# A change to a kernel

A Trainium2 kernel in raw Bass for eight cores. Each change is traced through the code before it is run; then its result is given, and at the end why.

## The inputs

From the reference program:

~~~python
D_MODEL = 1024
BATCH = 8
SEQ = 2048
DEPTH = 2
DEC_BATCH = 128
DEC_SEQ = 1
PAST_LEN = 16384
PAGE_SIZE = 128
N_META = 16
N_MIXERS = 2
N_POOL_LAYERS = (DEPTH + 1) // 2
N_RET_LAYERS = DEPTH // 2
POOL_WINDOWS = (2, 4, 8, 16)
POOL_GROUPS = len(POOL_WINDOWS)
POOL_GROUP_DIM = D_MODEL // POOL_GROUPS
POOL_BUF = max(POOL_WINDOWS) - 1
RET_HEADS = 4
RET_KDIM = D_MODEL // RET_HEADS
RET_VDIM = 2 * D_MODEL // RET_HEADS
RET_CHUNK = 128
ROPE_BASE = 10000.0
D_FF_RAW = -(-8 * D_MODEL // 3)
D_FF = -(-D_FF_RAW // 256) * 256
EPS = 1e-6
kernel_name = 'pool_retention_hybrid_step'
def setup_inputs(seed: int = 0) -> dict:
    key = jax.random.key(seed)
    ks = jax.random.split(key, 18)
    f32 = jnp.float32
    nrm = lambda k, shape, s: jax.random.normal(k, shape, f32) * s
    return {
        'x_prompt': nrm(ks[0], (BATCH, SEQ, D_MODEL), 1.0),
        'x_sample': nrm(ks[1], (DEC_BATCH, DEC_SEQ, D_MODEL), 1.0),
        'state_pool': nrm(ks[2], (N_POOL_LAYERS, DEC_BATCH, POOL_BUF, D_MODEL), 1.0),
        'state_ret': nrm(ks[3], (N_RET_LAYERS, DEC_BATCH, RET_HEADS, RET_KDIM, RET_VDIM), 0.1),
        'meta_tokens': nrm(ks[4], (N_META, D_MODEL), 1.0),
        'norm_mix': 1.0 + nrm(ks[5], (DEPTH, D_MODEL), 0.02),
        'norm_ffn': 1.0 + nrm(ks[6], (DEPTH, D_MODEL), 0.02),
        'norm_final': 1.0 + nrm(ks[7], (D_MODEL,), 0.02),
        'w_pool': nrm(ks[8], (N_POOL_LAYERS, POOL_GROUPS, POOL_GROUP_DIM, POOL_GROUP_DIM), POOL_GROUP_DIM ** -0.5),
        'pool_scale': 1.0 + nrm(ks[9], (N_POOL_LAYERS, D_MODEL), 0.02),
        'w_ret_in': nrm(ks[10], (N_RET_LAYERS, D_MODEL, 6 * D_MODEL), D_MODEL ** -0.5),
        'ret_gn_w': 1.0 + nrm(ks[11], (N_RET_LAYERS, 2 * D_MODEL), 0.02),
        'ret_gn_b': nrm(ks[12], (N_RET_LAYERS, 2 * D_MODEL), 0.02),
        'w_ret_out': nrm(ks[13], (N_RET_LAYERS, 2 * D_MODEL, D_MODEL), (2 * D_MODEL) ** -0.5),
        'w_ffn_gate': nrm(ks[14], (DEPTH, D_MODEL, D_FF), D_MODEL ** -0.5),
        'w_ffn_up': nrm(ks[15], (DEPTH, D_MODEL, D_FF), D_MODEL ** -0.5),
        'w_ffn_down': nrm(ks[16], (DEPTH, D_FF, D_MODEL), D_FF ** -0.5),
    }
~~~

## The kernel

This version passes the check below. Parts that the changes do not touch are left out, as marked.

~~~python
import contextlib
import ml_dtypes
import numpy as np
import concourse.bass as bass
import concourse.mybir as mybir
from concourse.bass_utils import run_bass_kernel_spmd
F32 = mybir.dt.float32
BF16 = mybir.dt.bfloat16
ACT = mybir.ActivationFunctionType
ALU = mybir.AluOpType
ENGS = ('pe', 'act', 'dve', 'pool', 'sp')
NCORES = 8
EPS = 1e-6
WINS = (2, 4, 8, 16)
class Op:
    __slots__ = ('eng', 'fn', 'deps', 'signal', 'sem', 'sigval', 'is_dma', 'idx', 'gidx', 'known', 'waits', 'rawdeps', 't')
    def __init__(self, eng, fn):
        self.eng = eng
        self.fn = fn
        self.deps = set()
        self.rawdeps = set()
        self.signal = False
        self.sem = None
# ... lines 24 to 36 left out
    dims.sort(key=lambda d: -d[0])
# ... lines 38 to 47 left out
class Prog:
    def __init__(self, nc, stack, quad_tensors=()):
# ... lines 50 to 53 left out
        self.sems = {e: stack.enter_context(nc.semaphore("s_" + e)) for e in ENGS if e != 'sp'}
# ... lines 55 to 59 left out
        self.free = {e: 0.0 for e in ENGS}
        self.dma_free = {'sp': 0.0, 'pool': 0.0}
    def _keys(self, ap):
        if isinstance(ap, str):
            return [(ap, 0, 1)]
        name = ap.tensor.name
        iv = _intervals(ap)
        if name in self.psum:
            return [((name, b), 0, 1) for b in sorted({x // 2048 for lo, hi in iv for x in (lo, hi - 1)})]
        if name in self.quad:
            row = ap.ap[0][0]
            p0 = ap.offset // row
            return [((name, q), lo, hi) for q in range(p0 // 32, (p0 + ap.ap[0][1] - 1) // 32 + 1) for lo, hi in iv]
        return [(name, lo, hi) for lo, hi in iv]
    def _touch(self, key, lo, hi, op, write):
        segs = self.segs.get(key)
        if segs is None:
# ... lines 77 to 112 left out
        self.segs[key] = out
    def _touch_psum(self, key, op, write):
        st = self.segs.get(key)
        if st is None:
# ... lines 117 to 129 left out
    def _mk(self, eng, fn, ins, outs, is_dma=False, cost=None, nbytes=0):
# ... lines 131 to 176 left out
        self.free[o.eng] = t + cost
        o.t = t + cost + late
    def op(self, eng, fn, ins=(), outs=(), cost=None):
        return self._mk(eng, fn, ins, outs, cost=cost)
    def dma(self, eng, pairs, ins=(), outs=(), sem=None, is_out=False, transpose=False):
        ent = self.dma_sems.get(sem)
        if ent is None:
            s = self.stack.enter_context(self.nc.semaphore("d%d" % len(self.dma_sems)))
            ent = self.dma_sems[sem] = [s, 0]
        s = ent[0]
        def fn(h, pairs=pairs, s=s):
            for (o_ap, i_ap) in pairs:
                (h.dma_start_transpose if transpose else h.dma_start)(out=o_ap, in_=i_ap).then_inc(s, 16)
            return None
        nbytes = sum(int(np.prod([d[1] for d in i_ap.ap])) * mybir.dt.size(i_ap.dtype) for _, i_ap in pairs)
        o = self._mk(eng, fn, ins, outs, is_dma=True, nbytes=nbytes)
        ent[1] += 16 * len(pairs)
        o.sem = s
        o.sigval = ent[1]
        if is_out:
            self.out_dmas.append(o)
        return o
    def finish(self):
        o = Op('sp', lambda h: None)
        o.deps = set(self.out_dmas)
        o.idx = len(self.ops['sp'])
        o.gidx = len(self.all)
        self.ops['sp'].append(o)
        self.all.append(o)
    def _resolve(self):
        cur = {e: {} for e in ENGS}
        for o in self.all:
            K = cur[o.eng]
            need = []
            for d in sorted(o.deps, key=lambda x: -x.gidx):
# ... lines 212 to 218 left out
                K = dict(K)
# ... lines 220 to 228 left out
    def emit(self):
# ... lines 230 to 238 left out
        def run(e, h):
            for o in self.ops[e]:
                best = {}
                for d in o.waits:
                    if best.get(id(d.sem), (0, None))[0] < d.sigval:
                        best[id(d.sem)] = (d.sigval, d.sem)
                for v, sem in best.values():
                    h.wait_ge(sem, v)
                ins = o.fn(h)
                if (not o.is_dma) and o.signal:
                    ins.then_inc(o.sem, 1)
        with nc.Block() as block:
            @block.tensor
            def _(h):
                run('pe', h)
            @block.scalar
            def _(h):
                run('act', h)
            @block.vector
            def _(h):
                run('dve', h)
            @block.gpsimd
            def _(h):
                run('pool', h)
            @block.sync
            def _(h):
                run('sp', h)
class Side:
    def __init__(self, prog):
        self.p = prog
        self.tasks = []
        self.busy = False
    def _when(self, x):
        if isinstance(x, Op):
            return x.t + 0.1
        if isinstance(x, tuple):
            return x[0].t - x[1]
        return self.p.free['pe'] + (x or 0.0)
    def add(self, gen, delay=0.0, front=False):
        ent = [self._when(delay), gen]
        if front:
            self.tasks.insert(0, ent)
        else:
            self.tasks.append(ent)
        return ent
    def poll(self):
        if self.busy:
            return
        self.busy = True
        for ent in list(self.tasks):
            if ent in self.tasks and ent[0] <= self.p.free['pe']:
                try:
                    ent[0] = self._when(next(ent[1]))
                except StopIteration:
                    self.tasks.remove(ent)
        self.busy = False
    def drain(self, ent):
        self.until(lambda: ent not in self.tasks)
    def until(self, cond):
        while not cond():
            nxt = min(e[0] for e in self.tasks)
            self.p.free['pe'] = max(self.p.free['pe'], nxt)
            self.poll()
NXA, NXB = 1056, 1040
TS = 128
OFF_S, OFF_M = 1024, 1040
C_NM0, C_NM1, C_NF0, C_NF1, C_NFIN, C_PS, C_GNW, C_GNB = 0, 8, 16, 24, 32, 40, 48, 64
C_VS, C_V8, C_GE, C_GES, C_NH, C_ID = 80, 112, 116, 148, 149, 157
C_D16 = NCF1 = C_ID + 128
C_AW = C_D16 + 256
C_BSP = C_AW + 128
NCF = C_BSP + 4 * 47
B_ID, B_ONE, B_CAU, B_BAND = 0, 128, 256, 384
B_SEAM = B_BAND + 4 * 143
NCB = B_SEAM + 4 * 15
def _gammas():
    return np.log(np.float32(1.0) - np.float32(2.0) ** (-5.0 - np.arange(4, dtype=np.float32))).astype(np.float32)
def _split(n, k):
    q, r = divmod(n, k)
    out, c = [], 0
    for i in range(k):
        w = q + (1 if i < r else 0)
        out.append((c, w))
        c += w
    return out
def build_program():
    nc = bass.Bass("TRN2", target_bir_lowering=False)
    def DI(name, shape):
        return nc.dram_tensor(name, list(shape), F32, kind="ExternalInput").ap()
    def DO(name, shape):
        return nc.dram_tensor(name, list(shape), F32, kind="ExternalOutput").ap()
    xTb = DI("xTb", [1024, 1024])
    xtok = DI("xtok", [2, 1024, 1024])
    xsp = DI("xsp", [2, 32, 1024])
    csd = DI("cs", [2, 128, NXA + 1024])
    cfd = DI("cf", [128, NCF])
    cbd = nc.dram_tensor("cb", [128, NCB], BF16, kind="ExternalInput").ap()
    gbd = DI("gb", [32, 1024])
    sp_prev = DI("sp_prev", [240, 1024])
# ... lines 338 to 352 left out
    sscr = nc.dram_tensor("sscr", [4, 128, 1024], F32, kind="Internal").ap()
    c_gu = nc.dram_tensor("c_gu", [2, 22, 128, 2048], BF16, kind="Internal").ap()
    c_d = nc.dram_tensor("c_d", [2, 2, 8, 128, 1408], BF16, kind="Internal").ap()
    vscr = nc.dram_tensor("vscr", [16, 4, 512], BF16, kind="Internal").ap()
# ... lines 357 to 359 left out
    with st:
        P = Prog(nc, st)
        sd = Side(P)
        def SB(name, shape, dt):
            return st.enter_context(nc.sbuf_tensor(name, list(shape), dt))
        def PS(name, shape):
            P.psum.add(name)
            return st.enter_context(nc.psum_tensor(name, list(shape), F32))
        hA = SB("hA", [128, 8, NXA], F32)
        hB = SB("hB", [128, 8, NXB], F32)
        xn = SB("xn", [128, 8, NXA], BF16)
        NW = 7
        W = [SB("w%d" % i, [128, 2048], BF16) for i in range(NW)]
        cs = SB("cs_sb", [128, 2, NXA], F32)
        U = SB("U", [128, 22592], BF16)
        FB = [SB("fb%d" % i, [128, 1024], F32) for i in range(3)]
# ... lines 376 to 388 left out
        on = [onT[:, i, :] for i in range(3)]
# ... lines 390 to 392 left out
        cf = SB("cf_sb", [128, NCF], F32)
        cb = SB("cb_sb", [128, NCB], BF16)
# ... lines 395 to 403 left out
        causal = cb[:, B_CAU:B_CAU + 128]
        def uview(off, k, n):
            return U[:, off:off + k * n].rearrange("p (k n) -> p k n", k=k)
        Q = [uview(0, 2, NXA), uview(2112, 2, NXA)]
        K = uview(4224, 2, NXA)
        G = [uview(10496, 4, NXB), uview(6336, 4, NXB)]
        V = uview(14656, 9, 512)
        PMt = uview(19264, 8, 128)
        KD = uview(20288, 9, 256)
        def kd(hf, h, t, k=1):
            if hf == 0 or h % 2 == 0:
                return KD[:, t:t + k, :]
            return (snb, snb2)[t // 4][:].rearrange("p a (b d) -> p (a b) d", d=256)[:, t % 4:t % 4 + k, :]
        HID = uview(10496, 11, NXA)
        PX = U[:, 0:2048].bitcast(F32)
        XNT = [U[:, 2048 + i * 1024:3072 + i * 1024] for i in range(5)]
        hBf = hB[:].rearrange("p k n -> p (k n)")
        WPF = hBf[:, 0:2048]
        WPS = hBf[:, 2048:3072].bitcast(BF16)
        PRV = hBf[:, 3072:5120].rearrange("p (k n) -> p k n", k=2)
        XT = [FB[0][:], FB[1][:], FB[2][:], U[:, 20480:22528].bitcast(F32), hBf[:, 5120:6144], hBf[:, 6144:7168],
              cs[:, 0, 0:1024], cs[:, 1, 0:1024]]
        XNA = [U[:, i * 1024:(i + 1) * 1024] for i in range(8)]
        XSA = U[:, 8192:10240].bitcast(F32)
        XRAW = U[:, 16384:18432].bitcast(F32)
        XGB = U[:, 18432:20480].bitcast(F32)
        XSB = snb2[:].rearrange("p a b -> p (a b)")
        DFA = [[on[0], on[1]], [snb[:, 0, :], snb[:, 1, :]]]
        XSN = U[:, 7168:9216].bitcast(F32)
        DF = uview(9216, 2, 512)
        SQB = uview(0, 8, 1024)
        def mm(out, lhsT, rhs, start, stop, skip=False, cost=None):
            n = rhs.free_size() * (4 if rhs.dtype == F32 else 1)
            return P.op('pe', lambda h: h.matmul(out, lhsT=lhsT, rhs=rhs, start=start, stop=stop, skip_group_check=skip),
                        ins=[lhsT, rhs], outs=[out], cost=max(n, 128) / 2400.0 + 0.003 if cost is None else cost)
        def xpose(out, in_, idn, start):
            return P.op('pe', lambda h: h.matmul(out, lhsT=in_, rhs=idn, start=start, stop=False, is_transpose=True,
                                                 skip_group_check=True), ins=[in_, idn], outs=[out], cost=0.06)
        def tr(out, in_, idn):
            return P.op('pe', lambda h: h.transpose(out, in_, idn), ins=[in_, idn], outs=[out], cost=0.056)
        def act(out, in_, func, scale=1.0, bias=None, accum=None):
            ins = [in_] + [a for a in (scale, bias) if a is not None and not isinstance(a, float)]
            kw = {}
            if bias is not None:
                kw['bias'] = bias
            if accum is not None:
                kw['accum_out'] = accum
            return P.op('act', lambda h: h.activation(out=out, in_=in_, func=func, scale=scale, **kw), ins=ins,
                        outs=[out] + ([accum] if accum is not None else []))
        def acopy(out, in_):
            return P.op('act', lambda h: h.copy(out=out, in_=in_), ins=[in_], outs=[out])
        def tt(out, a, b, op, eng='dve'):
            return P.op(eng, lambda h: h.tensor_tensor(out=out, in0=a, in1=b, op=op), ins=[a, b], outs=[out])
        def ts(out, a, s1, s2, op0, op1, eng='dve'):
            ins = [a] + [s for s in (s1, s2) if s is not None and not isinstance(s, float)]
            return P.op(eng, lambda h: h.tensor_scalar(out=out, in0=a, scalar1=s1, scalar2=s2, op0=op0, op1=op1),
                        ins=ins, outs=[out])
        def stto(out, a, s, b, op0, op1):
            ins = [a, b] + ([] if isinstance(s, float) else [s])
            return P.op('dve', lambda h: h.scalar_tensor_tensor(out=out, in0=a, scalar=s, in1=b, op0=op0, op1=op1),
                        ins=ins, outs=[out])
        def copy(out, in_, eng):
            return P.op(eng, lambda h: h.tensor_copy(out=out, in_=in_), ins=[in_], outs=[out])
        def load(out, in_, sem, eng='sp', ins=()):
            return P.dma(eng, [(out, in_)], ins=list(ins), outs=[out], sem=sem)
        def xpose_dma(out, in_, sem):
            return P.dma('sp', [(out, in_)], ins=[in_], outs=[out], sem=sem, transpose=True)
        def store(out, in_, sem, eng='sp', outs=()):
            return P.dma(eng, [(out, in_)], ins=[in_], outs=list(outs), sem=sem, is_out=True)
        ring = {'b': psM, 'i': 0}
        held = []
        def room(k):
            while sum(b not in held for b in ring['b']) < k:
                yield 0.3
        taken = {}
        def idle_since(b):
            k = P._keys(b[:])[0][0]
            st = P.segs.get(k)
            assert st is None or st[0].eng != 'pe' or not st[1]
            return max(st[0].t if st else 0.0, P.free['pe']), taken.get(k, 0)
        def bank(hold=False):
            sd.poll()
            b = min((x for x in ring['b'] if x not in held), key=idle_since)
            ring['i'] += 1
            taken[P._keys(b[:])[0][0]] = ring['i']
            if hold:
                held.append(b)
            return b
        VG = (3,)
        wl = []
        wkeep, wkept, wcast = {}, {}, []
        NCAST = 24
        def plan_ffn(l, first):
            for i in range(38):
                fh, k = divmod(i, 19)
                src = w_gu[l, fh * 11 + k] if k < 11 else w_d[l, fh, k - 11]
                kept = c_gu[l, fh * 11 + k] if k < 11 else c_d[l, fh, k - 11]
                key = 'wc%d_%d' % (l, i)
                if l == 0 and i > 4 and first:
                    wkeep[len(wl)] = (kept, key)
                elif l == 0 and i > 4 or l == 1 and i < NCAST:
                    wkept[len(wl)] = key
                    if first:
                        wcast.append((src, kept, key))
                    src = kept
                wl.append(src)
        def plan_ret():
            for h in range(4):
                wl.append(w_qk[h, 0])
                wl.append(w_qk[h, 1])
                for w in (w_v, w_g) if h in VG else (w_g, w_v):
                    wl.append(w[h, 0])
                    wl.append(w[h, 1])
                for i in range(2):
                    for k in ((2, 3) if h == 3 else (h - 1,) if h else ()):
                        wl.append(w_o[k, i])
# ... lines 520 to 527 left out
        def cast_gen(pace):
            t0 = P.free['pe']
            for i, (src, dst, key) in enumerate(wcast):
                n = src.shape[-1]
                b = hBf[:, 1024 * (i % 8):1024 * (i % 8) + 1024].bitcast(BF16)[:, 0:n]
                yield P.dma('pool', [(b, src)], outs=[b], sem=('wa', i % 8))
                P.dma('sp', [(dst, b)], ins=[b], outs=[key], sem=('wb', i % 8))
                made.add(key)
                yield max(0.0, t0 + pace * (i + 1) - P.free['pe'])
            copy(hB[:, :, 1024:1040], hA[:, :, 1024:1040], 'pool')
            xload(hB, xTb, 0, 512, 0)
            xload(hB, xTb, 512, 512, 1)
        wst = {'issued': 0, 'cur': 0, 'free': list(range(NW)), 'slot': {}}
        def wpump(most=1 << 30):
            while wst['free'] and wst['issued'] < min(len(wl), most):
                j = wst['issued']
                s = wst['free'].pop(0)
                wst['slot'][j] = s
                n = wl[j].shape[-1]
                assert j not in wkept or wkept[j] in made
                P.dma('pool', [(W[s][:, 0:n], wl[j])], ins=[wkept[j]] if j in wkept else [], outs=[W[s][:, 0:n]], sem=('w', s))
                wst['issued'] += 1
        def wget():
            wpump()
            j = wst['cur']
            assert j in wst['slot'], j
            wst['cur'] += 1
            if j in wkeep:
                dst, key = wkeep[j]
                made.add(key)
                src = W[wst['slot'][j]][:, 0:dst.shape[-1]]
                P.dma('sp', [(dst, src)], ins=[src], outs=[key], sem=('wc', wst['slot'][j]))
            return j, W[wst['slot'][j]]
        def wfree(j):
            wst['free'].append(wst['slot'][j])
            wpump()
        P.op('pool', lambda h: h.memset(rs4[0][:], 1.0), outs=[rs4[0][:]])
        P.op('pool', lambda h: h.tensor_tensor(out=rs4[0][:], in0=rs4[0][:], in1=rs4[0][:], op=ALU.pow), ins=[rs4[0][:]], outs=[rs4[0][:]])
        load(XT[0], xtok[0, 0:128, :], ('px', 0))
        load(cf[:, 0:NCF1], cfd[:, 0:NCF1], 'cf')
        load(XT[1], xtok[0, 128:256, :], ('px', 1))
        load(XRAW[0:32, :], xsp[0], 'xraw')
        load(cb[:], cbd[:, :], 'cb')
        load(XT[2], xtok[0, 256:384, :], ('px', 2))
        for g in range(4):
            load(WPF[:, g * 512:g * 512 + 512], wpool_d[:, g * 512:g * 512 + 512], ('wpf', g))
        for i in range(3, 8):
            load(XT[i], xtok[0, i * 128:(i + 1) * 128, :], ('px', i))
        load(cf[:, NCF1:NCF], cfd[:, NCF1:NCF], 'cf2')
        load(PRV[:, 0, :], sp_prev[0:128, :], 'prv0')
        load(PRV[0:112, 1, :], sp_prev[128:240, :], 'prv1')
        load(XGB[0:32, :], gbd[:, :], 'xgb')
        sqlast = [None]
        def square(h, sq, m, c0, n):
            sqlast[0] = act(sq[:, m, c0:c0 + n], h[:, m, c0:c0 + n], ACT.Square)
            return sqlast[0]
        nrm = {'i': 0}
        def rsq(dst, src, eps, n, k, eng='dve'):
            ts(dst, src, eps, None, ALU.add, ALU.bypass, eng)
            return P.op('pool', lambda h: h.tensor_tensor(out=dst, in0=dst, in1=cf[0:n, C_NH:C_NH + k], op=ALU.pow),
                        ins=[dst, cf[0:n, C_NH:C_NH + k]], outs=[dst], cost=0.4 + 0.18 * k)
        xpend = []
        handoff = []
        def xn_norm(h, sq, wcol, c0, n, **kw):
            xpend.append((c0, c0 + n, sd.add(norm_gen(h, sq, wcol, c0, n, after=sqlast[0], **kw), front=True)))
            handoff.append(xpend[-1])
        def need(c0, n):
            for e in list(xpend):
                if e[0] < c0 + n and e[1] > c0:
                    sd.drain(e[2])
                    xpend.remove(e)
                    if e in handoff:
                        handoff.remove(e)
        def norm_stat(r, sq, c0, n):
            pb = bank()
            tl = [(o, min(128, n - o)) for o in range(0, n, 128)]
            for i, (o, w) in enumerate(tl):
                for c in range(8):
                    mm(pb[0:w, i:i + 1], sq[:, c, c0 + o:c0 + o + w], onesb[:, 0:1], c == 0, c == 7)
            return rsq(r[:, 0:len(tl)], pb[:, 0:len(tl)], 1024.0 * EPS, 128, len(tl))
        def norm_gen(h, sq, wcol, c0, n, after=None, final=None, stat=None, pause=None):
# ... lines 609 to 631 left out
            held.remove(pb)
        def rstat(src, n, junk, k):
            q = ssq[k % 9]
            act(junk, src, ACT.Square, accum=q[0:n, 0:1])
            return q[0:n, 1:2], rsq(q[0:n, 1:2], q[0:n, 0:1], 1024.0 * EPS, n, 1, 'pool')
        PSB = U[:, 10240:12288].bitcast(F32)
        def scale_bc():
            for i in range(2):
                pb = bank()
                for c in range(4):
                    col = cf[:, C_PS + 4 * i + c:C_PS + 4 * i + c + 1]
                    tr(pb[:, c * 128:(c + 1) * 128], col.to_broadcast([128, 128]), cf[:, C_ID:C_ID + 128])
                copy(PSB[:, i * 512:(i + 1) * 512], pb[:], 'dve')
        def scale_wpool(g):
            o = g * 512
            tt(WPS[:, o:o + 512].rearrange("p (k n) -> p k n", k=2), WPF[:, o:o + 512].rearrange("p (k n) -> p k n", k=2),
               PSB[:, g * 256:(g + 1) * 256].unsqueeze(1).to_broadcast([128, 2, 256]), ALU.mult, 'pool')
        def stat_a(i):
            if i == 8:
                r = rstat(XRAW[0:32, :], 32, XSB[0:32, :], 8)[0]
                def scale():
                    ts(XSA[0:32, :], XRAW[0:32, :], r, 32.0, ALU.mult, ALU.mult)
                    copy(XSB[0:32, :], XSA[0:32, :], 'dve')
            else:
                r = rstat(XT[i], 128, XNA[i], i)[0]
                def scale():
                    ts(XNA[i], XT[i], r, 32.0, ALU.mult, ALU.mult, 'dve' if i < 3 else 'pool')
            return scale
        def pool_a(s0, T, special, ahead, pumps=()):
            wp = WPS[:].rearrange("p (g k n) -> p g k n", g=4, k=2)
            n = 128 * T
            nt = n + (32 if special else 0)
            c0 = s0 * 128
            def front(g):
                bd = B_BAND + g * 143
                DF = DFA[g % 2]
                for j in range(2):
                    c = 2 * g + j
                    pd = bank(True)
                    cc = slice(c * 128, (c + 1) * 128)
                    for s in range(T):
                        w = min(143, n - 128 * s)
                        mm(pd[:, 128 * s:128 * s + w], XNA[s0 + s][:, cc], cb[:, bd:bd + w], s == 0, False, skip=True)
                    if s0 == 0:
                        mm(pd[:, 0:15], XSB[0:32, cc], cb[0:32, B_SEAM + g * 15:B_SEAM + g * 15 + 15], False, True, skip=True)
                    else:
                        mm(pd[:, 0:15], XNA[s0 - 1][96:128, cc], cb[96:128, bd + 128:bd + 143], False, True, skip=True)
                    gcol = cf[:, C_NM0 + c:C_NM0 + c + 1]
                    if special:
                        bs = C_BSP + g * 47
                        pp = bank()
                        mm(pp[:, 0:32], XSA[0:32, cc], cf[0:32, bs:bs + 32], True, False, skip=True)
                        for kc, kn in ((0, 128), (1, 112)):
                            off = C_AW + (kc * 4 + g) * 16
                            mm(pp[:, 32:48], PRV[0:kn, kc, cc], cf[0:kn, off:off + 16], False, kc == 1, skip=True)
                        acopy(pvs[:, j, :], pp[:, 32:48])
                        stto(DF[j][:, n:n + 16], pp[:, 0:16], gcol, pvs[:, j, :], ALU.mult, ALU.add)
                        ts(DF[j][:, n + 16:n + 32], pp[:, 16:32], gcol, None, ALU.mult, ALU.bypass)
                    x = act(DF[j][:, 0:n], pd[:, 0:n], ACT.Copy, scale=gcol)
                    held.remove(pd)
                pbs = []
                for m in range(2):
                    cm = 2 * g + m
                    cc = slice(cm * 128, (cm + 1) * 128)
                    pb = bank(True)
                    pbs.append(pb)
                    for s in range(T):
                        xpose(pb[:, 128 * s:128 * s + 128], XT[s0 + s][:, cc], cf[:, C_ID:C_ID + 128], s == 0)
                    if special:
                        xpose(pb[:, n:n + 32], XRAW[0:32, cc], cf[0:32, C_ID:C_ID + 32], False)
                return pbs, x
            def back(g, pbs):
                for m in range(2):
                    cm = 2 * g + m
                    pb = pbs[m]
                    for k in range(2):
                        mm(pb[:, 0:nt], wp[:, g, k, m * 128:(m + 1) * 128], DFA[g % 2][k][:, 0:nt], False, k == 1, skip=True)
                    copy(hA[:, cm, c0:c0 + nt], pb[:, 0:nt], 'dve')
                    held.remove(pb)
                for m in range(2):
                    cm = 2 * g + m
                    hs = hA[:, cm, c0:c0 + nt]
                    sqlast[0] = square(hA, xn, cm, c0, nt) if m == 0 and g != 1 else tt(xn[:, cm, c0:c0 + nt], hs, hs, ALU.mult)
            yield from room(4)
            nxt, x = front(0)
            late = []
            for g in range(4):
                cur = nxt
                yield x
                if g < 3:
                    yield from room(4)
                    nxt, x = front(g + 1)
                back(g, cur)
                if g == 3:
                    break
                for f in late:
                    f()
                late = [stat_a(i) for i in ahead[g:g + 1]]
                if g < len(pumps):
                    wpump(pumps[g])
            ng = norm_gen(hA, xn, C_NF0, c0, nt)
# ... lines 733 to 741 left out
        def pool_gen(h, xts, wtile):
# ... lines 743 to 749 left out
            def ld(i):
                if i < 8 and i not in loaded:
                    b = xi[0] % nx
                    xi[0] += 1
                    loaded[i] = (b, load(xts[b], xtok[1, i * 128:(i + 1) * 128, :], ('px', b)))
# ... lines 755 to 760 left out
            for blk in range(2):
# ... lines 762 to 771 left out
                for g in range(4):
                    bd = B_BAND + g * 143
                    for j in range(2):
                        c = 2 * g + j
                        pd = bank()
                        cc = slice(c * 128, (c + 1) * 128)
                        for s in range(4):
                            n = min(143, 512 - 128 * s)
                            mm(pd[:, 128 * s:128 * s + n], XNT[(4 * blk + s) % 5][:, cc], cb[:, bd:bd + n], s == 0, False, skip=True)
                        if blk == 0:
                            mm(pd[:, 0:15], XSN[0:32, cc], cf[0:32, C_BSP + g * 47 + 32:C_BSP + g * 47 + 47], False, True, skip=True)
                        else:
                            mm(pd[:, 0:15], XNT[3][96:128, cc], cb[96:128, bd + 128:bd + 143], False, True, skip=True)
                        x = act(DF[:, j, :], pd[:], ACT.Copy, scale=cf[:, C_NM0 + c:C_NM0 + c + 1])
                    yield x
                    for m in range(2):
# ... lines 788 to 801 left out
            yield 3.0
        def hadd(h, m, c0, n, pb):
            tt(h[:, m, c0:c0 + n], pb[:, 0:n], h[:, m, c0:c0 + n], ALU.add)
        sgi = [0]
        def ffn(h, blocks, exit_fn, sq, entry=3, xm=4, at_down=None, mid=None, tail=None):
            mid = mid or blocks
            tail = tail or blocks
            def gate_up(wt, ci, c0, n):
                wv = wt[:].rearrange("p (k n) -> p k n", k=8)
                need(c0, n)
                pg = bank(True)
                for k in range(8):
                    mm(pg[:, 0:n], wv[:, k, 0:128], xn[:, k, c0:c0 + n], k == 0, k == 7)
                pu = bank()
                for k in range(8):
                    mm(pu[:, 0:n], wv[:, k, 128:256], xn[:, k, c0:c0 + n], k == 0, k == 7)
                sg = sgv[sgi[0] % 4][:, 0:n]
                sgi[0] += 1
                act(sg, pg[:, 0:n], ACT.Silu)
                held.remove(pg)
                tt(HID[:, ci, c0:c0 + n], pu[:, 0:n], sg, ALU.mult)
                sd.poll()
            def down(wt, m, c0, n, last):
                wv = wt[:, 0:1408].rearrange("p (k n) -> p k n", k=11)
                pb = bank()
                for k in range(11):
                    mm(pb[:, 0:n], wv[:, k, :], HID[:, k, c0:c0 + n], k == 0, k == 10)
                hadd(h, m, c0, n, pb)
                if last:
                    square(h, sq, m, c0, n)
                sd.poll()
            for fh in range(2):
                j = 0
                while j < 11:
# ... lines 836 to 838 left out
                    for bi, (c0, n) in enumerate(bl):
                        for i, (wj, wt) in enumerate(tl):
                            gate_up(wt, j + i, c0, n)
                            if bi == len(bl) - 1:
                                wfree(wj)
                    j += ne
                last = fh == 1
                if last and at_down is not None:
                    at_down()
                m = 0
# ... lines 849 to 866 left out
        def gn_stats(po, n, eps_ap):
            s = stt[stx[0] % 3]
            stx[0] += 1
            P.op('dve', lambda h: h.bn_stats(out=s[0:n, 0:6], in_=po), ins=[po], outs=[s[0:n, 0:6]], cost=0.7)
            P.op('dve', lambda h: h.bn_aggr(out=s[0:n, 6:8], in_=s[0:n, 0:6]), ins=[s[0:n, 0:6]], outs=[s[0:n, 6:8]])
            rsq(s[0:n, 8:9], s[0:n, 7:8], eps_ap, n, 1)
            x = ts(s[0:n, 9:10], s[0:n, 6:7], s[0:n, 8:9], -1.0, ALU.mult, ALU.mult, 'pool')
            return s, x
        def gate_gen(po, n, h, eps_ap, gdst, gsrc, after=None, guard=None, freed=None):
# ... lines 876 to 981 left out
        def qk_proj(hf, h, blocks, outer):
            wk = wget()
            wq = wget()
            def one(wt, dst, c0, n):
                wv = wt[:].rearrange("p (k n) -> p k n", k=8)
                need(c0, n)
# ... lines 988 to 1069 left out
        def g_one(wt, h, i, m, c0, n):
            wv = wt[:].rearrange("p (k n) -> p k n", k=8)
            pb = bank()
            for k in range(8):
                mm(pb[:, 0:n], wv[:, k, m * 128:(m + 1) * 128], xn[:, k, c0:c0 + n], k == 0, k == 7)
            act(G[h % 2][:, 2 * i + m, c0:c0 + n], pb[:, 0:n], ACT.Silu)
            if i == 1 and m == 1:
                gdone[h] = c0 + n
            sd.poll()
        def g_proj(hf, h, blocks):
            for i in range(2):
                wj, wt = wget()
                for m in range(2):
                    for c0, n in blocks:
                        g_one(wt, h, i, m, c0, n)
                wfree(wj)
            if hf == 0:
                copy(gS[:, h, :, :], G[h % 2][:, :, 1024:1040], 'pool')
# ... lines 1088 to 1130 left out
            def past(x, d):
                return P.free['pe'] > x.t + d
# ... lines 1133 to 1156 left out
            def v_load(b, p):
                if b < nb1[0]:
                    src = vscr[b:b + 1, 2 * p:2 * p + 2, :].rearrange("o a b -> o (a b)").to_broadcast([128, 1024])
                    loads['v', b, p] = load(vA[p], src, ('vb', p), ins=['vscr%d' % h for h in (2 * p, 2 * p + 1)])
                elif b < 16 and p == 1:
                    src = vscr[b:b + 1, :, :].rearrange("o a b -> o (a b)").to_broadcast([128, 2048])
                    loads['v', b, 0] = loads['v', b, 1] = load(vB[b % 2], src, ('vb', b % 2), ins=['vscr%d' % h for h in range(4)])
# ... lines 1164 to 1171 left out
            def rows(b, q, sn, x):
                while not past(x, 1.5):
                    yield 0.2
                for c in range(2):
                    for hd in range(4):
                        mm(psU[32 * hd:32 * hd + 16, :], q[:, 2 * hd + c, :], sn[hd][:, 512 * c:512 * c + 512], False,
                           b == 15 and c == 1, skip=True)
                out[0] = b + 1
# ... lines 1180 to 1229 left out
            def col(o):
                return cf[:, o:o + 16].rearrange("p (h e) -> p e h", h=4).unsqueeze(3).to_broadcast([128, 4, 4, 16])
# ... lines 1232 to 1238 left out
        def free_a():
            return len(samp['fin']) == 3 and not any(e in sd.tasks for e in samp['fin'])
# ... lines 1241 to 1268 left out
        GAPS = (2.5, 2.5, 2.5, 1.0)
        def xload(h, xT, c0, n, k, eng='sp'):
            load(h[:, :, c0:c0 + n], xT.rearrange("(k p) n -> p k n", p=128)[:, :, c0:c0 + n], ('x', k), eng)
        FA0 = _split(NXA, 3)
# ... lines 1273 to 1275 left out
        def run_all(gen):
            for _ in gen:
                pass
        FA = [(0, 384), (384, 384), (768, 288)]
# ... lines 1280 to 1286 left out
        wpump(2)
        run_all(pool_a(0, 3, False, (3, 4, 5), (3, 4)))
        def pool_rest():
            ents = []
            for (c0, n), a in zip(FA[1:], ((3, 3, False, (6, 7)), (6, 2, True, ()))):
                def g(a=a, prev=list(ents)):
                    while any(e in sd.tasks for e in prev):
                        yield 0.3
                    yield from pool_a(*a)
                ents.append(sd.add(g()))
                xpend.append((c0, c0 + n, ents[-1]))
        pool_rest()
        def exitN(h, wcol):
            def f(bi, c0, n):
                xn_norm(h, xn, wcol, c0, n)
            return f
        ffn(hA, FA, exitN(hA, C_NM1), xn, entry=5, at_down=lambda: ring.update(b=psM + [psU]))
        load(cs[:], csd[:, :, 0:NXA].rearrange("c p n -> p c n"), 'cs')
        P.dma('sp', [(nps_prev[:, :, :], sp_prev.rearrange("(b j) d -> b j d", j=15)[:, 1:15, :])], sem='npsprev', is_out=True)
# ... lines 1306 to 1310 left out
        def stat_b():
            while pent in sd.tasks:
                yield 0.5
            for i, (c0, n) in enumerate(F512):
                for m in range(8):
                    x = act(SQB[:, m, c0:c0 + n], hB[:, m, c0:c0 + n], ACT.Square)
                    yield 1.0
                yield x
                yield norm_stat(rsB[:, i, :], SQB, c0, n)
        bent = sd.add(stat_b())
        def nB():
            sd.drain(bent)
            for i, (c0, n) in enumerate(F512):
                xpend.append((c0, c0 + n, sd.add(norm_gen(hB, None, C_NF0, c0, n, stat=rsB[:, i, :]))))
        def exitA(bi, c0, n):
            samp['fin'].append(sd.add(norm_gen(hA, SQB, C_NFIN, c0, n, after=sqlast[0], final=(yTa, 'ya'), pause=5.0)))
        ffn(hA, A3, exitA, SQB, at_down=nB, mid=F512)
        def cs_b():
            while len(stored) < 48:
                yield 0.5
            for c in range(2):
                load(cs[:, c, 0:1024], csd[c, :, NXA:NXA + 1024], ('cs', c))
                yield 0.5
        csent = sd.add(cs_b(), delay=170.0)
        ffn(hB, F512, exitN(hB, C_NM1), xn, tail=A3)
        sd.drain(csent)
        ret(1, hB, A3, _split(1024, 2), B3, exitN(hB, C_NF1))
        def exitB(bi, c0, n):
            sd.add(norm_gen(hB, xn, C_NFIN, c0, n, after=sqlast[0], final=(yTb, 'yb')), front=True)
        ffn(hB, B3, exitB, xn)
# ... lines 1341 to 1346 left out
def _const_tables():
    lg = _gammas().astype(np.float64)
    cf = np.zeros((128, NCF), np.float32)
    cb = np.zeros((128, NCB), np.float32)
# ... lines 1351 to 1361 left out
    for g, w in enumerate(WINS):
        for r in range(240):
            b, jj = divmod(r, 15)
            if jj >= 16 - w:
                cf[r % 128, C_AW + ((r // 128) * 4 + g) * 16 + b] = 1.0 / w
        s = np.arange(128)[:, None]
        t = np.arange(143)[None, :]
        cb[:, B_BAND + g * 143:B_BAND + (g + 1) * 143] = np.where((t >= s) & (t < s + w), 1.0 / w, 0.0) - (t == s)
        o = C_BSP + g * 47
        cf[0:16, o:o + 16] = np.eye(16) * (1.0 / w - 1.0)
        s = np.arange(16)[:, None]
        t = np.arange(16)[None, :]
        cf[16:32, o + 16:o + 32] = np.where((t >= s) & (t < s + w), 1.0 / np.minimum(t + 1, w), 0.0) - (t == s)
        t = np.arange(15)[None, :]
        cf[16:32, o + 32:o + 47] = np.where(t + 16 - s < w, 1.0 / w, 0.0)
        cb[16:32, B_SEAM + g * 15:B_SEAM + (g + 1) * 15] = np.where(t + 16 - s < w, 1.0 / w, 0.0)
        cb[:, B_ID:B_ID + 128] = np.eye(128)
    cb[:, B_ONE:B_ONE + 128] = 1.0
    cb[:, B_CAU:B_CAU + 128] = (j[None, :] >= j[:, None])
    theta = (1.0 / (np.float32(10000.0) ** np.linspace(0.0, 1.0, 128, dtype=np.float32))).astype(np.float32)
    pos = np.concatenate([np.arange(16, 1040), np.full(16, 16384), np.arange(0, 16), np.arange(1040, 2064)]).astype(np.float32)
# ... lines 1383 to 1385 left out
def _vec8(v):
    return np.ascontiguousarray(v.reshape(-1, 128).T)
def _pm(a):
    lead, kk, n = a.shape[:-2], a.shape[-2] // 128, a.shape[-1]
    return np.ascontiguousarray(a.reshape(*lead, kk, 128, n).swapaxes(-3, -2).reshape(*lead, 128, kk * n))
_CACHE = {}
def kernel(x_prompt, x_sample, state_pool, state_ret, meta_tokens, norm_mix, norm_ffn, norm_final,
           w_pool, pool_scale, w_ret_in, ret_gn_w, ret_gn_b, w_ret_out, w_ffn_gate, w_ffn_up, w_ffn_down):
    f = lambda a: np.asarray(a, dtype=np.float32)
    x_prompt, x_sample, state_pool, state_ret, meta_tokens = map(f, (x_prompt, x_sample, state_pool, state_ret, meta_tokens))
# ... lines 1396 to 1412 left out
    def halves(a):
        return np.concatenate([a[:, 0::2], a[:, 1::2]], axis=1)
# ... lines 1415 to 1422 left out
    for b in range(NCORES):
        xp = x_prompt[b]
        xs_ = x_sample[b * 16:(b + 1) * 16, 0, :]
        in_maps.append(dict(shared, **{
            "xTb": np.ascontiguousarray(xp[1024:2048].T),
            "xtok": np.ascontiguousarray(xp.reshape(2, 1024, 1024)),
            "xsp": np.ascontiguousarray(np.stack([np.concatenate([xs_, meta_tokens]), np.concatenate([xp[2032:2048], xp[1008:1024]])])),
            "sp_prev": np.ascontiguousarray(state_pool[0, b * 16:(b + 1) * 16].reshape(240, 1024)),
            "sret": np.ascontiguousarray(state_ret[0, b * 16:(b + 1) * 16].reshape(16, 4, 128, 1024)),
        }))
    res = run_bass_kernel_spmd(nc, in_maps, core_ids=list(range(NCORES)))
    R = res.results
# ... lines 1435 to 1452 left out
~~~

## The check

Each version is built for the chip and then run in the instruction-level simulator with its race detector on. The run must end, and the outputs must be finite and agree with the reference within bounds. A version can fail by a data race, a semaphore race, a deadlock, NaN or inf, wrong values, a read of memory that it has not written, or a refusal by the build. The simulator fills memory that was never written with NaN and refuses most reads of bytes that still belong to an earlier tile. The race detector takes semaphore waits and drains, with what follows from them, as order. Queue order serves between TensorE's matmuls and transposes, except in the row-tile case below; on another engine it does not order a compute instruction's write after an earlier compute instruction's read, whatever the distance. It also counts as data races, when nothing orders them, two engines on one PSUM bank and 32-partition quadrant, reads included; two matmuls from different row tiles of one tiling mode into one bank and quadrant; and two Pool instructions in which different Q7 cores both read or both write the same 16 partitions, the cores being counted from each operand's start partition. A wait on an engine's compute instruction covers its earlier compute instructions. Most reads of SBUF or PSUM bytes last written under another tensor's name are refused, padding included.

## Change 1, to the kernel above

~~~diff
--- before.py
+++ after.py
@@ -305,12 +305,13 @@
 C_NM0, C_NM1, C_NF0, C_NF1, C_NFIN, C_PS, C_GNW, C_GNB = 0, 8, 16, 24, 32, 40, 48, 64
 C_VS, C_V8, C_GE, C_GES, C_NH, C_ID = 80, 112, 116, 148, 149, 157
 C_D16 = NCF1 = C_ID + 128
-C_AW = C_D16 + 256
-C_BSP = C_AW + 128
-NCF = C_BSP + 4 * 47
+C_BSP = C_D16 + 256
+NCF = C_BSP + 4 * 15
 B_ID, B_ONE, B_CAU, B_BAND = 0, 128, 256, 384
 B_SEAM = B_BAND + 4 * 143
-NCB = B_SEAM + 4 * 15
+B_SP3 = B_SEAM + 4 * 15
+B_AW = B_SP3 + 4 * 32
+NCB = B_AW + 8 * 16
 def _gammas():
     return np.log(np.float32(1.0) - np.float32(2.0) ** (-5.0 - np.arange(4, dtype=np.float32))).astype(np.float32)
 def _split(n, k):
@@ -327,6 +328,7 @@
         return nc.dram_tensor(name, list(shape), F32, kind="ExternalInput").ap()
     def DO(name, shape):
         return nc.dram_tensor(name, list(shape), F32, kind="ExternalOutput").ap()
+    xTa = DI("xTa", [1024, NXA])
     xTb = DI("xTb", [1024, 1024])
     xtok = DI("xtok", [2, 1024, 1024])
     xsp = DI("xsp", [2, 32, 1024])
@@ -428,6 +430,7 @@
         XRAW = U[:, 16384:18432].bitcast(F32)
         XGB = U[:, 18432:20480].bitcast(F32)
         XSB = snb2[:].rearrange("p a b -> p (a b)")
+        PRH = hBf[:, 0:2048].bitcast(BF16).rearrange("p (i k n) -> p i k n", i=2, k=2)
         DFA = [[on[0], on[1]], [snb[:, 0, :], snb[:, 1, :]]]
         XSN = U[:, 7168:9216].bitcast(F32)
         DF = uview(9216, 2, 512)
@@ -499,9 +502,9 @@
                 src = w_gu[l, fh * 11 + k] if k < 11 else w_d[l, fh, k - 11]
                 kept = c_gu[l, fh * 11 + k] if k < 11 else c_d[l, fh, k - 11]
                 key = 'wc%d_%d' % (l, i)
-                if l == 0 and i > 4 and first:
+                if l == 0 and first:
                     wkeep[len(wl)] = (kept, key)
-                elif l == 0 and i > 4 or l == 1 and i < NCAST:
+                elif l == 0 or l == 1 and i < NCAST:
                     wkept[len(wl)] = key
                     if first:
                         wcast.append((src, kept, key))
@@ -538,8 +541,9 @@
             xload(hB, xTb, 0, 512, 0)
             xload(hB, xTb, 512, 512, 1)
         wst = {'issued': 0, 'cur': 0, 'free': list(range(NW)), 'slot': {}}
+        wcap = [5]
         def wpump(most=1 << 30):
-            while wst['free'] and wst['issued'] < min(len(wl), most):
+            while wst['free'] and wst['issued'] < min(len(wl), most, wcap[0]):
                 j = wst['issued']
                 s = wst['free'].pop(0)
                 wst['slot'][j] = s
@@ -552,12 +556,15 @@
             j = wst['cur']
             assert j in wst['slot'], j
             wst['cur'] += 1
+            if j > 4:
+                wback(j)
+            return j, W[wst['slot'][j]]
+        def wback(j, ins=()):
             if j in wkeep:
                 dst, key = wkeep[j]
                 made.add(key)
                 src = W[wst['slot'][j]][:, 0:dst.shape[-1]]
-                P.dma('sp', [(dst, src)], ins=[src], outs=[key], sem=('wc', wst['slot'][j]))
-            return j, W[wst['slot'][j]]
+                P.dma('sp', [(dst, src)], ins=[src] + list(ins), outs=[key], sem=('wc', wst['slot'][j]))
         def wfree(j):
             wst['free'].append(wst['slot'][j])
             wpump()
@@ -571,12 +578,11 @@
         load(XT[2], xtok[0, 256:384, :], ('px', 2))
         for g in range(4):
             load(WPF[:, g * 512:g * 512 + 512], wpool_d[:, g * 512:g * 512 + 512], ('wpf', g))
-        for i in range(3, 8):
+        def hload(c0, n, i):
+            load(hA[:, :, c0:c0 + n], xTa.rearrange("(k p) n -> p k n", p=128)[:, :, c0:c0 + n], ('hx', i))
+        for i in range(3, 6):
             load(XT[i], xtok[0, i * 128:(i + 1) * 128, :], ('px', i))
-        load(cf[:, NCF1:NCF], cfd[:, NCF1:NCF], 'cf2')
-        load(PRV[:, 0, :], sp_prev[0:128, :], 'prv0')
-        load(PRV[0:112, 1, :], sp_prev[128:240, :], 'prv1')
-        load(XGB[0:32, :], gbd[:, :], 'xgb')
+        hload(384, 384, 0)
         sqlast = [None]
         def square(h, sq, m, c0, n):
             sqlast[0] = act(sq[:, m, c0:c0 + n], h[:, m, c0:c0 + n], ACT.Square)
@@ -657,7 +663,33 @@
                 def scale():
                     ts(XNA[i], XT[i], r, 32.0, ALU.mult, ALU.mult, 'dve' if i < 3 else 'pool')
             return scale
-        def pool_a(s0, T, special, ahead, pumps=()):
+        lates = []
+        def late_loads():
+            for i in range(6, 8):
+                lates.append(load(XT[i], xtok[0, i * 128:(i + 1) * 128, :], ('px', i), ins=[hA[:, 1, 384:768]]))
+            lates.append(load(PRV[:, 0, :], sp_prev[0:128, :], 'prv0'))
+            lates.append(load(PRV[0:112, 1, :], sp_prev[128:240, :], 'prv1'))
+            hload(768, 288, 1)
+            load(cf[:, NCF1:NCF], cfd[:, NCF1:NCF], 'cf2')
+            load(XGB[0:32, :], gbd[:, :], 'xgb')
+            wcap[0] = 1 << 30
+        def split_prev():
+            tt(XSB[32:64, :], XSA[0:32, :], XSB[0:32, :], ALU.subtract)
+            copy(XSB[64:96, :], XSB[0:32, :], 'dve')
+            while not lates:
+                yield 0.3
+            f = []
+            for i in (6, 7):
+                yield lates[i - 6]
+                f.append(stat_a(i))
+            for x in f:
+                yield 0.8
+                x()
+            for k, kn in ((0, 128), (1, 112)):
+                yield lates[2 + k]
+                yield acopy(PRH[0:kn, 0, k, :], PRV[0:kn, k, :])
+                tt(PRH[0:kn, 1, k, :], PRV[0:kn, k, :], PRH[0:kn, 0, k, :], ALU.subtract, 'pool')
+        def pool_a(s0, T, special, ahead, pumps=(), hook=None):
             wp = WPS[:].rearrange("p (g k n) -> p g k n", g=4, k=2)
             n = 128 * T
             nt = n + (32 if special else 0)
@@ -678,36 +710,37 @@
                         mm(pd[:, 0:15], XNA[s0 - 1][96:128, cc], cb[96:128, bd + 128:bd + 143], False, True, skip=True)
                     gcol = cf[:, C_NM0 + c:C_NM0 + c + 1]
                     if special:
-                        bs = C_BSP + g * 47
                         pp = bank()
-                        mm(pp[:, 0:32], XSA[0:32, cc], cf[0:32, bs:bs + 32], True, False, skip=True)
+                        mm(pp[:, 0:32], XSB[0:96, cc], cb[0:96, B_SP3 + g * 32:B_SP3 + g * 32 + 32], True, False, skip=True)
                         for kc, kn in ((0, 128), (1, 112)):
-                            off = C_AW + (kc * 4 + g) * 16
-                            mm(pp[:, 32:48], PRV[0:kn, kc, cc], cf[0:kn, off:off + 16], False, kc == 1, skip=True)
+                            off = B_AW + (kc * 4 + g) * 16
+                            for i in range(2):
+                                mm(pp[:, 32:48], PRH[0:kn, i, kc, cc], cb[0:kn, off:off + 16], False, kc == 1 and i == 1, skip=True)
                         acopy(pvs[:, j, :], pp[:, 32:48])
                         stto(DF[j][:, n:n + 16], pp[:, 0:16], gcol, pvs[:, j, :], ALU.mult, ALU.add)
                         ts(DF[j][:, n + 16:n + 32], pp[:, 16:32], gcol, None, ALU.mult, ALU.bypass)
                     x = act(DF[j][:, 0:n], pd[:, 0:n], ACT.Copy, scale=gcol)
                     held.remove(pd)
                 pbs = []
-                for m in range(2):
+                for m in range(2 if s0 == 0 else 0):
                     cm = 2 * g + m
                     cc = slice(cm * 128, (cm + 1) * 128)
                     pb = bank(True)
                     pbs.append(pb)
                     for s in range(T):
                         xpose(pb[:, 128 * s:128 * s + 128], XT[s0 + s][:, cc], cf[:, C_ID:C_ID + 128], s == 0)
-                    if special:
-                        xpose(pb[:, n:n + 32], XRAW[0:32, cc], cf[0:32, C_ID:C_ID + 32], False)
                 return pbs, x
             def back(g, pbs):
                 for m in range(2):
                     cm = 2 * g + m
-                    pb = pbs[m]
+                    pb = pbs[m] if pbs else bank()
                     for k in range(2):
-                        mm(pb[:, 0:nt], wp[:, g, k, m * 128:(m + 1) * 128], DFA[g % 2][k][:, 0:nt], False, k == 1, skip=True)
-                    copy(hA[:, cm, c0:c0 + nt], pb[:, 0:nt], 'dve')
-                    held.remove(pb)
+                        mm(pb[:, 0:nt], wp[:, g, k, m * 128:(m + 1) * 128], DFA[g % 2][k][:, 0:nt], s0 > 0 and k == 0, k == 1, skip=True)
+                    if pbs:
+                        copy(hA[:, cm, c0:c0 + nt], pb[:, 0:nt], 'dve')
+                        held.remove(pb)
+                    else:
+                        hadd(hA, cm, c0, nt, pb)
                 for m in range(2):
                     cm = 2 * g + m
                     hs = hA[:, cm, c0:c0 + nt]
@@ -722,6 +755,8 @@
                     yield from room(4)
                     nxt, x = front(g + 1)
                 back(g, cur)
+                if hook is not None and g == 0:
+                    hook()
                 if g == 3:
                     break
                 for f in late:
@@ -779,7 +814,7 @@
                             n = min(143, 512 - 128 * s)
                             mm(pd[:, 128 * s:128 * s + n], XNT[(4 * blk + s) % 5][:, cc], cb[:, bd:bd + n], s == 0, False, skip=True)
                         if blk == 0:
-                            mm(pd[:, 0:15], XSN[0:32, cc], cf[0:32, C_BSP + g * 47 + 32:C_BSP + g * 47 + 47], False, True, skip=True)
+                            mm(pd[:, 0:15], XSN[0:32, cc], cf[0:32, C_BSP + g * 15:C_BSP + g * 15 + 15], False, True, skip=True)
                         else:
                             mm(pd[:, 0:15], XNT[3][96:128, cc], cb[96:128, bd + 128:bd + 143], False, True, skip=True)
                         x = act(DF[:, j, :], pd[:], ACT.Copy, scale=cf[:, C_NM0 + c:C_NM0 + c + 1])
@@ -839,6 +874,8 @@
                     for bi, (c0, n) in enumerate(bl):
                         for i, (wj, wt) in enumerate(tl):
                             gate_up(wt, j + i, c0, n)
+                            if bi == 1 and wj < 5:
+                                wback(wj, [xn[:, 7, c0:c0 + n]])
                             if bi == len(bl) - 1:
                                 wfree(wj)
                     j += ne
@@ -1288,8 +1325,10 @@
         run_all(pool_a(0, 3, False, (3, 4, 5), (3, 4)))
         def pool_rest():
             ents = []
-            for (c0, n), a in zip(FA[1:], ((3, 3, False, (6, 7)), (6, 2, True, ()))):
+            for (c0, n), a in zip(FA[1:], ((3, 3, False, (), (), late_loads), (6, 2, True, ()))):
                 def g(a=a, prev=list(ents)):
+                    if a[2]:
+                        yield from split_prev()
                     while any(e in sd.tasks for e in prev):
                         yield 0.3
                     yield from pool_a(*a)
@@ -1363,17 +1402,21 @@
         for r in range(240):
             b, jj = divmod(r, 15)
             if jj >= 16 - w:
-                cf[r % 128, C_AW + ((r // 128) * 4 + g) * 16 + b] = 1.0 / w
+                cb[r % 128, B_AW + ((r // 128) * 4 + g) * 16 + b] = 1.0 / w
         s = np.arange(128)[:, None]
         t = np.arange(143)[None, :]
         cb[:, B_BAND + g * 143:B_BAND + (g + 1) * 143] = np.where((t >= s) & (t < s + w), 1.0 / w, 0.0) - (t == s)
-        o = C_BSP + g * 47
-        cf[0:16, o:o + 16] = np.eye(16) * (1.0 / w - 1.0)
+        c = np.zeros((32, 32), np.float32)
+        c[0:16, 0:16] = np.eye(16) * (1.0 / w - 1.0)
         s = np.arange(16)[:, None]
         t = np.arange(16)[None, :]
-        cf[16:32, o + 16:o + 32] = np.where((t >= s) & (t < s + w), 1.0 / np.minimum(t + 1, w), 0.0) - (t == s)
+        c[16:32, 16:32] = np.where((t >= s) & (t < s + w), 1.0 / np.minimum(t + 1, w), 0.0) - (t == s)
+        hi = c.astype(ml_dtypes.bfloat16).astype(np.float32)
+        o = B_SP3 + g * 32
+        cb[0:32, o:o + 32] = cb[32:64, o:o + 32] = hi
+        cb[64:96, o:o + 32] = c - hi
         t = np.arange(15)[None, :]
-        cf[16:32, o + 32:o + 47] = np.where(t + 16 - s < w, 1.0 / w, 0.0)
+        cf[16:32, C_BSP + g * 15:C_BSP + (g + 1) * 15] = np.where(t + 16 - s < w, 1.0 / w, 0.0)
         cb[16:32, B_SEAM + g * 15:B_SEAM + (g + 1) * 15] = np.where(t + 16 - s < w, 1.0 / w, 0.0)
         cb[:, B_ID:B_ID + 128] = np.eye(128)
     cb[:, B_ONE:B_ONE + 128] = 1.0
@@ -1424,6 +1467,7 @@
         xp = x_prompt[b]
         xs_ = x_sample[b * 16:(b + 1) * 16, 0, :]
         in_maps.append(dict(shared, **{
+            "xTa": np.ascontiguousarray(np.concatenate([xp[0:1024], xs_, meta_tokens]).T),
             "xTb": np.ascontiguousarray(xp[1024:2048].T),
             "xtok": np.ascontiguousarray(xp.reshape(2, 1024, 1024)),
             "xsp": np.ascontiguousarray(np.stack([np.concatenate([xs_, meta_tokens]), np.concatenate([xp[2032:2048], xp[1008:1024]])])),
~~~

### Trace

1. The hunks, in order.
- Constants: `C_AW` leaves `cf`; `C_BSP = C_D16 + 256`, 4×15 columns; `cb` gains `B_SP3` (4×32) and `B_AW` (8×16).
- New DRAM input `xTa` [1024, 1056].
- `PRH`: bf16 view of `hBf[:, 0:2048]`, the bytes of `WPF`.
- `plan_ffn`: weights 0..4 of layer 0 also kept in `c_gu`.
- `wcap = [5]` caps `wpump`.
- `wget` splits off `wback`; j ≤ 4 is written back later.
- Start loads: `XT[6]`, `XT[7]`, `cf2`, `PRV`, `XGB` move out; `hload(384, 384, 0)` fills `hA[:, :, 384:768]`.
- `late_loads`, `split_prev`: writes to `XSB[32:96]` and `PRH`, `stat_a(6)`, `stat_a(7)`.
- `front`: bf16 `pp` matmuls; transposes only for `s0 == 0`.
- `back`: for `s0 > 0` a fresh bank, start flag at k = 0, `hadd`.
- `hook()` after `back(0)`.
- `pool_gen`: new `C_BSP` offset.
- `ffn`: `wback` at `bi == 1`, `wj < 5`.
- `pool_rest`: new arguments, `split_prev` first in the special task.
- Host tables and `xTa`.

2. Constants. C_ID = 157, NCF1 = 285, C_BSP = 541, NCF = 601. B_SEAM = 384 + 572 = 956, B_SP3 = 1016, B_AW = 1144, NCB = 1272. Last AW read: (1·4+3)·16 + 16 = 128, column 1272, in bounds. `cb` grows 512 B, `cf` shrinks 1024 B. The `pool_gen` read at `C_BSP + g*15` matches the table write at the same offset.

3. The three-part product. Rows 0:32 of `XSB` hold hi(x), rows 32:64 x − hi(x), rows 64:96 hi(x); `cb` rows hold hi(c), hi(c), c − hi(c). The sum lacks only lo·lo. K = 96 starts at partition 0 for both operands. Are the new VectorE operands legal? `tt(XSB[32:64], XSA[0:32], XSB[0:32])` has both SBUF inputs at partition 0; only the output starts at 32. The Pool `tt` reads `PRV[0:kn]` and `PRH[0:kn]` and writes `PRH[0:kn]`, all SBUF from partition 0, so each Q7 core stays on its own 16 partitions. The call of `stat_a(8)` that writes `XSB[0:32]` is not in the printed lines.

4. `PRH` over `WPF`. Shape [128, 2, 2, 1024] bf16 = 8192 B, the size of `WPF`. The `acopy` names its half, `PRH[0:kn, 0, k]`, in `outs`, so the tracker sees the earlier `scale_wpool` reads of those bytes under tensor `hB`; `_touch` and `_resolve` are left out. Matmuls read `PRH[0:kn, i, kc]`, exactly the rows written (128, then 112). `XT[4]` at 5120 and `PRV` at 3072:5120 lie outside.

5. Flags in `pp`. The first matmul has the start flag and writes partitions 0:128; the Trainium skill, PSUM — Partial Sum Buffer, states that this clears the written-bits of the whole bank on those quadrants. Columns 32:48: (kc 0, i 0) overwrites, the other three add. In `back` with `s0 > 0`, k = 0 starts and k = 1 adds; nt = 384 and 288, under 512. `hadd` then adds `hA`, whose columns 1024:1056 in `xTa` are samples then meta tokens, the order of `xsp[0]`.

6. `back` takes `bank()` without hold; can a poll steal it? `pool_a` for `s0 > 0` runs inside `poll`, where `busy` is True, so the inner `sd.poll()` returns at once. Matmuls and `hadd` are emitted without a yield, and the next taker depends on the `hadd` read.

7. Order of emission. Task 1 runs `front(0)`, yield, `front(1)`, `back(0)`, `hook()`. Task 2 spins on `while not lates`, then runs `stat_a(6)`, `stat_a(7)` and both scales before `pool_a(6, 2, True)`. Block 3..5 reads `XNA[3..5]` and `XNA[2]` only. `hload(768, 288, 1)` precedes block 3's `hadd` in emission, with `outs` on `hA`. `cf2` (columns 285:601) is now read only by `pool_gen` among printed lines, and that runs after the first `ffn`. `XGB` readers are left out.

8. `XT[6]`, `XT[7]` are `cs[:, 0]`, `cs[:, 1]`; semaphores ('px', 6), ('px', 7) start at 0 and reach 16. Their `ins` is the `hadd` result `hA[:, 1, 384:768]`, a pure delay with no cycle: that `hadd` needs no later sync-queue DMA.

9. `wcap`. With `entry=5` the first group takes weights 0..4, slots 0..4. Block bi = 0 needs columns 0:384. At bi = 1, `need(384, 384)` drains task 1, so `wcap[0]` is lifted before the first `wfree` at bi = 2, and `wget` for j = 5 pumps first. The assert on the slot holds.

10. `wback` for j = 0..4. Emitted at bi = 1, before `wfree(wj)` at bi = 2, so the refill of the slot depends on the write-back read. This needs at least three blocks, or two with `wback` first; the `wback` line stands above `wfree` in both cases. Does it repeat? `wj` is the global index, passing 0..4 once per list, and j steps by `ne`, so each gets one call. If `bl` for this group has bi = 1 once, ('wc', s) reaches 16, and the next use of that semaphore follows the refill, which waited for 16. `made.add` happens long before the second pass, where `wkept` now names keys wc0_0..4 as `ins`.

11. Reads of unwritten PSUM. No new read: `pp[:, 0:48]` and `pb[:, 0:nt]` are all written.

12. Same-engine neighbours. `tt` into `XSB[32:64]` and `copy` into `XSB[64:96]` both read `XSB[0:32]`; `quad_tensors` is empty by default, so the tracker keys by columns and treats all three as overlapping, which only adds dependencies. `XSB` is `snb2`, distinct from `snb` in `DFA`. The `junk` write of `rstat` covers rows 0:32 only.

13. Row tiles. Is there a new pair from different row tiles in one bank? In `pp`: K = 96, 128, 112, all from partition 0, one row position. The `pd` seam matmul at 96:128 is unchanged, but its neighbours change: for `s0 = 3` the transposes into other banks are gone. In `front`, `pd` for j = 0 and j = 1 are both taken with hold but `held.remove(pd)` frees the first; a reuse follows the ScalarE read of it, which waited on the seam matmul. For the special block `XSB[0:32]` is no longer a K = 32 operand into `pp`, which removes a small row tile.

14. Removed waits. The transposes read `XT[3..7]` and `XRAW` on TensorE. Later writers of `FB`, `U`, `hB`, `cs` still depend on the remaining ScalarE and Pool readers through the tracker.

15. Weighing. No printed line yields a certain fault. The riskiest new access is the `PRH` write over `WPF`, closed for the half that `acopy` writes by its `outs=[out]` under tensor `hB`; next is the late write-back, closed by `wback` standing before `wfree`. The remaining doubt lies in left-out readers of `cf2` and `XGB` and in `_resolve`. The forecast is a pass.

Verdict before the run: it passes the check (chance of passing: 66 in 100).

### Result

The version passed the check. It also gave the right result on a Trainium2 chip.

## Why change 1 passed

A near version failed with a data race:

~~~text
RaceCondition: Serialization hazard (Pool instruction with Q7 core 2 writing SBUF partitions 32-47 then Pool instruction with Q7 core 0 writing SBUF partitions 32-47): the earlier instruction is Pool instruction #32 and engine Pool is only synchronized with Pool instructions through #30 when the current instruction issues; two Q7 cores both reading, or both writing, the same 16 SBUF partitions at the same time can corrupt data and hang the Pool engine (seen on trn2 hardware). Make the Pool engine wait for the earlier instruction's completion before it issues the current one.
Earlier instruction:
[cut]
~~~

From that version to this one:

~~~diff
--- before.py
+++ after.py
@@ -675,6 +675,6 @@
             wcap[0] = 1 << 30
         def split_prev():
-            tt(XSB[32:64, :], XSA[0:32, :], XSB[0:32, :], ALU.subtract, 'pool')
-            copy(XSB[64:96, :], XSB[0:32, :], 'pool')
+            tt(XSB[32:64, :], XSA[0:32, :], XSB[0:32, :], ALU.subtract)
+            copy(XSB[64:96, :], XSB[0:32, :], 'dve')
             while not lates:
                 yield 0.3
~~~

The weak spot is the pair of writes in `split_prev` whose output starts above partition 0: `tt(XSB[32:64, :], XSA[0:32, :], XSB[0:32, :], ALU.subtract)` and `copy(XSB[64:96, :], XSB[0:32, :], 'dve')`. Both run on VectorE, so no Q7 core is involved.

The near version ran both on Pool. The deciding rule comes from the check and its message: cores are counted from each operand's start partition, and two cores must not write the same 16 partitions unordered. The output `XSB[32:64]` puts core 0 on partitions 32-47, so that `tt` is likely the later instruction. The earlier one, Pool #32, is cut; it is likely a write starting at partition 0, such as the `pow` in `rsq`, where core 2 holds 32-47. Such a write touches other bytes, so the kernel's tracker likely saw no dependency, and Pool had waited only through #30.

The near version on a chip: not run.

The Pool `tt` into `PRH[0:kn, 1, k, :]` stays on Pool and holds because all three operands start at partition 0.

The trace in hindsight. Step 3 came closest: it found the `tt` into `XSB[32:64]` on VectorE and the Pool `tt` at partition 0. It did not see that the engine choice closes the risk, and step 15 ranked `PRH` first.

Step 13 is false: "`XSB[0:32]` is no longer a K = 32 operand into `pp`"; that operand was `XSA[0:32, cc]`. Step 14 is false for `XRAW`: "remaining ScalarE and Pool readers"; its readers in `stat_a` are ScalarE and VectorE. The same holds for `FB`: `XT[0..2]` are scaled on VectorE, and their transposes remain.

Step 7 is false in "`hload(768, 288, 1)` precedes block 3's `hadd` in emission": `hook()` stands after `back(g, cur)` for g = 0, so the two `hadd` calls of that `back` are emitted first. What the code needs is that the load precedes the `hadd` of the special block, and it does. Step 3's "The sum lacks only lo·lo" leaves out the rounding of both low parts to BF16.

Steps 4, 6, 9, 10 and 12 rested on left-out lines (`_touch`, `_resolve`, `_touch_psum`, the grouping in `ffn`, `_intervals`). The passes settle the doubts on the late `cf2` and `XGB` loads.

To carry over. When a change adds an elementwise write whose output starts at partition 32 or 64 while its inputs start at 0, check its engine. On Pool, count the Q7 cores from each operand's start partition and look for a wait on the neighbouring Pool instructions, even those on other tensors.
